# A change to a kernel

A Trainium2 kernel in raw Bass. Each change is traced through the code before it is run; then its result is given, and at the end why.

## The inputs

From the reference program:

~~~python
D_MODEL = 1024
BATCH = 1
SEQ = 2048
DEPTH = 1
DEC_BATCH = 8
DEC_SEQ = 4
PAST_LEN = 2048
PAGE_SIZE = 128
D_MIX = D_MODEL
N_GROUPS = 4
GROUP_W = D_MIX // N_GROUPS
HEAD_DIM = 64
FOX_HEADS = GROUP_W // HEAD_DIM
HGRN_HEADS = GROUP_W // HEAD_DIM
HGRN_CHUNK = 64
NSA_HEADS = GROUP_W // HEAD_DIM
NSA_KV_ROWS = 6
NSA_CMP_BLOCK = 32
NSA_SEL_BLOCK = 64
NSA_TOPK = 16
NSA_WINDOW = 512
LRU_WIDTH = GROUP_W
LRU_BLOCKS = 4
LRU_CONV = 4
LRU_C = 8.0
MEM_LEN = 256
XA_HEADS = 4
XA_HEAD_DIM = 64
D_FF = 4 * D_MODEL
Q_BLOCK = 128
N_NORMS = 6
EPS = 1e-6
NEG_BIG = -1e30
SEL_FORCED = 1e9
SEL_INVALID = -1e9
LB_FLOOR = 1e-30
SPLIT_SIZES = (GROUP_W, GROUP_W, GROUP_W, FOX_HEADS,
               GROUP_W, GROUP_W, GROUP_W, GROUP_W,
               GROUP_W, NSA_KV_ROWS * HEAD_DIM, 3 * NSA_HEADS,
               LRU_WIDTH, LRU_WIDTH)
D_PROJ = sum(SPLIT_SIZES)
kernel_name = 'hymba_fox_hgrn2_nsa_rglru_step'
F32 = jnp.float32
~~~

The reference program's inputs, by name, type and shape:

~~~text
x_prompt: float32 [1, 2048, 1024]
mem_prompt: float32 [1, 256, 1024]
x_sample: float32 [8, 4, 1024]
cache_fox_kv: float32 [1, 160, 128, 2, 4, 64]
cache_fox_logf: float32 [1, 160, 128, 4]
cache_nsa_kv: float32 [1, 160, 128, 4, 64]
state_nsa_win: float32 [1, 8, 512, 2, 64]
state_hgrn: float32 [1, 8, 4, 64, 64]
state_lru_h: float32 [1, 8, 256]
state_lru_conv: float32 [1, 8, 3, 256]
cache_xa_kv: float32 [1, 8, 256, 2, 4, 64]
page_table: int32 [8, 16]
w_in: float32 [1, 1024, 2960]
b_fox_f: float32 [1, 4]
hgrn_lower: float32 [1, 256]
nsa_cmp_w: float32 [1, 2, 32, 64]
lru_conv_w: float32 [1, 4, 256]
lru_conv_b: float32 [1, 256]
lru_wa: float32 [1, 4, 64, 64]
lru_ba: float32 [1, 256]
lru_wx: float32 [1, 4, 64, 64]
lru_bx: float32 [1, 256]
lru_lambda: float32 [1, 256]
g_mix: float32 [1, 1024]
w_out: float32 [1, 1024, 1024]
g_mem: float32 [1, 1024]
xa_wq: float32 [1, 1024, 256]
xa_wkv: float32 [1, 1024, 512]
xa_wo: float32 [1, 256, 1024]
w_ff1: float32 [1, 1024, 4096]
w_ff2: float32 [1, 4096, 1024]
norms: float32 [1, 6, 1024]
~~~

## The kernel

This version passes the check below. Parts that the changes do not touch are left out, as marked.

~~~python
from contextlib import ExitStack
import concourse.bass as bass
from concourse import mybir
F32 = mybir.dt.float32
I32 = mybir.dt.int32
ALU = mybir.AluOpType
ACT = mybir.ActivationFunctionType
AX = mybir.AxisListType
D = 1024
L = 2048
NB, NT = 8, 4
TS = NB * NT
T = L + TS
# ... lines 14 to 16 left out
HD = 64
NH = 4
GW = 256
FF = 4096
MEM = 256
WIN = 512
P = 128
KC = D // P
TB = 512
NBLK = L // TB
TILES = TB // P
# ... lines 28 to 53 left out
LN_EXP = "natural_log_exp_and_others"
# ... lines 55 to 62 left out
        done = self.ctx.__exit__(*a)
# ... lines 64 to 67 left out
        Room.zeroed = self.owned
        return done
    def sb(self, name, shape, dt=F32):
        return self.ctx.enter_context(self.nc.sbuf_tensor(f"{self.tag}_{name}", shape, dt))
    def ps(self, name, shape, dt=F32):
        return self.ctx.enter_context(self.nc.psum_tensor(f"{self.tag}_{name}", shape, dt))
    def sem(self, name):
        self.owned.append(self.nc.alloc_semaphore(f"{self.tag}_{name}"))
        return self.owned[-1]
    def pool_sem(self, name):
        return self.nc.alloc_semaphore(f"{self.tag}_{name}")
    def pool_sems(self, name, n):
        return [self.pool_sem(f"{name}{k}") for k in range(n)]
    def sems(self, name, n):
        return [self.sem(f"{name}{k}") for k in range(n)]
    def block(self):
        return self.ctx.enter_context(self.nc.Block())
def bc(ap, axis, n):
    ap = ap.unsqueeze(axis)
    return ap.broadcast_to([n if k == axis else s for k, s in enumerate(ap.shape)])
def hold(engine, passed, sem, value):
    engine.wait_ge(sem, value)
    engine.sem_inc(passed, 1)
# ... lines 91 to 93 left out
        block = r.block()
# ... lines 95 to 114 left out
        def _(dve):
            nc.vector.memset(K["pairones"][:], 0.0).then_inc(zeroed, 1)
            dve.wait_ge(zeroed, 1)
            nc.vector.memset(K["pairones"][0:HD, 0:HD], 1.0)
            nc.vector.memset(K["pairones"][HD:P, HD:P], 1.0)
# ... lines 120 to 140 left out
        for g, (kind, _) in enumerate(PROJ):
# ... lines 142 to 163 left out
    last = first_of[0, 5]
# ... lines 165 to 179 left out
        xn = r.sb("xn", [P, 2, D])
        squares = r.sb("squares", [P, D])
        ss, lnss, rstd = r.sb("ss", [P, 2]), r.sb("lnss", [P, 2]), r.sb("rstd", [P, 2])
# ... lines 183 to 194 left out
        p_turn = r.ps("turn", [P, KC * P])
        p_mm = r.ps("mm", [P, 4, 512])
        p_tr = r.ps("tr", [P, 2, 512])
        consts, small_loaded, small_split = r.sem("consts"), r.sem("small_loaded"), r.sem("small_split")
        x_loaded, w_loaded = r.pool_sems("x_loaded", 3), r.pool_sems("w_loaded", NR)
        ss_done, ln_done, rstd_done = r.sem("ss_done"), r.sem("ln_done"), r.sem("rstd_done")
        xn_done, turned, hf_done, hi_done, lo_done = (r.sem(n) for n in ("xn_done", "turned", "hf_done", "hi_done", "lo_done"))
# ... lines 202 to 207 left out
        block = r.block()
# ... lines 209 to 425 left out
            def normalise(t):
                n, rows = prep_n[t], rows_of(t)
                dve.wait_ge(rstd_done, n + 1)
                if n >= 2:
                    dve.wait_ge(turned, n - 1)
                v.tensor_scalar(xn[0:rows, n % 2, :], x[0:rows, n % 3, :], rstd[0:rows, n % 2:n % 2 + 1], None,
                                ALU.mult).then_inc(xn_done, 1)
# ... lines 433 to 601 left out
    def __init__(self, engine, sem, i=0, per=0):
        self.engine, self.sem, self.start, self.per, self.n = engine, sem, i * per, per, 0
# ... lines 604 to 623 left out
    step(v.scalar_tensor_tensor(out=work, in0=imp, scalar=0.0, in1=off, op0=ALU.is_lt, op1=ALU.max))
    step.closed(v.tensor_single_scalar(bias_out, work, NEG, ALU.mult), passed)
def stage_select(nc, I, O, S, K):
    PAIR = 2
# ... lines 628 to 631 left out
        bias = r.sb("bias", [16, 1])
# ... lines 633 to 647 left out
        p_s = r.ps("p_s", [P, 2, 512])
        p_t = r.ps("p_t", [P, PAIR, 512])
        p_b = r.ps("p_b", [P, 512])
        p_o = r.ps("p_o", [P, PAIR, 512])
        p_l = r.ps("p_l", [P, 512])
        loaded, biased, absd, expd_g, lnd, lsd, summed, zero = (r.sem(n) for n in (
            "loaded", "biased", "absd", "exp_g", "ln", "logsig", "summed", "zero"))
        gated, lf_turned, lf_out, g_stored = (r.sem(n) for n in ("gated", "lf_turned", "lf_out", "g_stored"))
        ready, w_turned, prepared, masks, steps = (r.sem(n) for n in ("ready", "w_turned", "prepared", "masks", "steps"))
        q_loaded, scored, shifted, expd, probs, turned, copied, o_done, o_out = (
            r.sem(n) for n in ("q_loaded", "scored", "shifted", "exp", "probs", "turned", "copied", "o_done", "o_out"))
        b_stored, o_stored = r.sems("b_stored", 2), r.sems("o_stored", 2)
        block = r.block()
# ... lines 661 to 726 left out
                    nc.tensor.transpose(p_b[0:NSEL, u * P:(u + 1) * P], sbias[:, i % 2, u, :], K["ident"][:])
                    for h in range(NH):
                        last = nc.tensor.transpose(p_t[0:NCMP, u, h * P:(h + 1) * P], e[:, i % 2, u, h, :], K["ident"][:])
                last.then_inc(turned, 1)
            def weigh(i):
                pe.wait_ge(copied, 2 * i + 2)
                if i:
                    pe.wait_ge(o_out, i)
                for u in range(PAIR):
                    last = mm(p_o[0:HD, u, :], vc[:, HD:P], pT[:, i % 2, u, :], start=True, stop=True)
                last.then_inc(o_done, 1)
            pe.wait_ge(ready, 48)
            nc.tensor.transpose(p_t[:, 0, 0:32], w_rows[:], K["ident"][0:32, 0:32]).then_inc(w_turned, 1)
            pe.wait_ge(prepared, 1)
            nc.tensor.transpose(p_t[0:NCMP, 1, 0:P], kvT[:], K["ident"][:]).then_inc(w_turned, 1)
# ... lines 742 to 770 left out
            def take(i):
                act.wait_ge(turned, i + 1)
                if i >= 2:
                    act.wait_ge(b_stored[i % 2], 16 * (i // 2))
                    act.wait_ge(o_done, i - 1)
                s_.activation(bT[:, i % 2, :], p_b[0:NSEL, 0:PAIR * P], ACT.Copy).then_inc(copied, 1)
                s_.activation(pT[:, i % 2, :, :], p_t[0:NCMP, :, :], ACT.Copy).then_inc(copied, 1)
# ... lines 778 to 877 left out
    steps = []
# ... lines 879 to 903 left out
        self.steps = [plan_scores(kind == "win") for kind, _ in JOBS]
# ... lines 905 to 918 left out
        for first, second in self.chunks:
# ... lines 920 to 936 left out
def stage_attend(nc, I, O, S, K):
# ... lines 938 to 940 left out
    with Room(nc, "att") as r:
# ... lines 942 to 949 left out
        m, mm, mT = r.sb("m", [P, 32]), r.sb("mm", [P, 2, 2, 16]), r.sb("mT", [64, P], F32R)
        mh = r.sb("mh", [P, 2, 16], F32R)
        c_raw, c_hi, c_lo = r.sb("c_raw", [64, P]), r.sb("c_hi", [64, P], F32R), r.sb("c_lo", [64, P], F32R)
        ident, tri, low = (r.sb(n, [P, P], F32R) for n in ("ident_r", "tri_r", "low_r"))
        p, p_o = r.ps("p", [P, 7, TB]), r.ps("p_o", [P, TB])
# ... lines 955 to 960 left out
        scored, expd, masked, summed0, summed1, pv = (r.sem(n) for n in ("scored", "exp", "masked", "summed0", "summed1", "pv"))
        d_mm, ln_done, rec_done, o_out = (r.sem(n) for n in ("d_mm", "ln_done", "rec_done", "o_out"))
        stored = r.sems("stored", 2)
        block = r.block()
# ... lines 965 to 1007 left out
        def _(pool):
# ... lines 1009 to 1025 left out
            def mask(a, n):
# ... lines 1027 to 1029 left out
                G = plan.step0[a] + n
# ... lines 1031 to 1040 left out
            def accumulate(a, n):
                j, _, x0, x1, _, name, first, _ = plan.steps[a][n]
                G = plan.step0[a] + n
# ... lines 1044 to 1156 left out
        def _(pe):
            mmul = nc.tensor.matmul
            def score(a, n, h):
                j, kt, x0, x1, _, _, _, _ = plan.steps[a][n]
                G = plan.step0[a] + n
# ... lines 1162 to 1200 left out
            def turn(a):
                u = plan.piece0[a] + len(plan.pieces[a])
                pe.wait_ge(m_ready, a + 1)
                wait_piece_bank(a, u)
                nc.tensor.transpose(p[0:64, piece_bank(a, u), 0:P], mm[:].rearrange("p h l t -> p (h l t)"), K["ident"][:]
                                    ).then_inc(pieced, 1)
            def weigh(a, n):
                j, kt, x0, x1, _, _, first, final = plan.steps[a][n]
                G = plan.step0[a] + n
# ... lines 1210 to 1247 left out
        def _(act):
# ... lines 1249 to 1266 left out
            def exponent(a, n, h):
                _, _, x0, x1, _, _, _, _ = plan.steps[a][n]
                G = plan.step0[a] + n
                act.wait_ge(scored, 2 * G + h + 1)
                if G >= NE // 2:
                    act.wait_ge(pv, G - NE // 2 + 1)
                    act.wait_ge(summed1 if h else summed0, G - NE // 2 + 1)
                s_.activation(e[:, (2 * G + h) % NE, x0:x1], p[:, score_at[2 * G + h] % 4, x0:x1], ACT.Exp).then_inc(expd, 1)
            def reciprocal(b):
                act.wait_ge(d_mm, b + 1)
                act.wait_ge(o_out, b)
                s_.activation(rec[:], p[:, sum_at[b] % 4, :], ACT.Ln).then_inc(ln_done, 1)
                act.wait_ge(ln_done, b + 1)
                s_.activation(rec[:], rec[:], ACT.Exp, scale=-1.0).then_inc(rec_done, 1)
# ... lines 1281 to 1300 left out
        def _(dve):
# ... lines 1302 to 1332 left out
            def rows(a):
                u = plan.piece0[a] + len(plan.pieces[a])
                dve.wait_ge(pieced, u + 1)
                if a:
                    dve.wait_ge(m_row, 64 * a)
                step(w.tensor_single_scalar(mT[:], p[0:64, piece_bank(a, u), 0:P], -1.0, ALU.mult))
                dve.sem_inc(reduced, 1)
                dve.sem_inc(m_turned, 1)
            def accumulate(a, n):
                j, _, x0, x1, _, name, first, _ = plan.steps[a][n]
                G = plan.step0[a] + n
# ... lines 1344 to 1421 left out
        step = Steps(dve, vs)
# ... lines 1423 to 1429 left out
        step(v.scalar_tensor_tensor(out=a[:], in0=z[:], scalar=-1.0, in1=z[:], op0=ALU.mult, op1=ALU.max))
# ... lines 1431 to 1433 left out
        step(v.scalar_tensor_tensor(out=a[:], in0=z[:], scalar=0.0, in1=a[:], op0=ALU.min, op1=ALU.subtract))
# ... lines 1435 to 1452 left out
        step = Steps(act, as_)
# ... lines 1454 to 1477 left out
        a, tmp = r.sb("a", [P, 3, 2, TB]), r.sb("tmp", [P, 2, TB])
# ... lines 1479 to 1488 left out
        sq, rs = r.sb("sq", [P, 2, TB]), r.sb("rs", [P, 2, TB])
# ... lines 1490 to 1493 left out
        p_t, p_on = r.ps("p_t", [P, 512]), r.ps("p_on", [P, 512])
        p_o, p_n = p_on[:, 0:2 * P].rearrange("p (c t) -> p c t", c=2), p_on[:, 2 * P:]
        z_loaded, v_loaded, consts, masks = r.sems("z_loaded", 4), r.sems("v_loaded", 2), r.sem("consts"), r.sem("masks")
        steps, act_steps, bounds_dve, bounds_act = (r.sem(n) for n in ("steps", "act_steps", "bounds_dve", "bounds_act"))
# ... lines 1498 to 1500 left out
        paired, masked, updated, su, o_done, o_out = (r.sem(n) for n in (
            "paired", "masked", "updated", "su", "o_done", "o_out"))
        sqd, summed, lnd, rsd, normed, o_stored = (r.sem(n) for n in ("sqd", "summed", "lnd", "rsd", "normed", "o_stored"))
        stored = r.sem("stored")
        block = r.block()
# ... lines 1506 to 1715 left out
            def norm(k):
                dve.wait_ge(rsd, k + 1)
                step(w.tensor_tensor(o[:, k % 2], o[:, k % 2], rs[:], ALU.mult))
                w.tensor_tensor(o[:, k % 2], o[:, k % 2], z[:, k % 4, 2], ALU.mult).then_inc(normed, 1)
# ... lines 1720 to 1796 left out
                    last = nc.tensor.transpose(p_t[:, c * P:(c + 1) * P], ex[:, u, NL, c, :], K["ident"][:])
# ... lines 1798 to 1816 left out
def stage_lru(nc, I, O, S, K):
    NCOL = 416
    NP_ = T // NCOL
# ... lines 1820 to 1825 left out
        rows, cols = r.sb("rows", [NROWS, GW]), r.sb("cols", [P, 2, NROWS])
# ... lines 1827 to 1829 left out
        p_g, p_t, p_f = r.ps("p_g", [P, 4, 512]), r.ps("p_t", [P, 512]), r.ps("p_f", [P, 512])
        x_loaded, xs_loaded, g_loaded = r.sems("x_loaded", 2), r.sems("xs_loaded", 2), r.sems("g_loaded", 2)
        rows_loaded, w_loaded, zeroed = r.sem("rows_loaded"), r.sem("w_loaded"), r.sem("zeroed")
        turned, vs, as_ = r.sem("turned"), r.sem("steps_dve"), r.sem("steps_act")
# ... lines 1834 to 1837 left out
        fin_ready, fin_turned, fin_out, y_done, stored = (r.sem(n) for n in (
            "fin_ready", "fin_turned", "fin_out", "y_done", "stored"))
        block = r.block()
# ... lines 1841 to 1856 left out
                last = nc.tensor.transpose(p_t[:, c * P:c * P + NROWS], rows[:, c * P:(c + 1) * P], K["ident"][0:NROWS, 0:NROWS])
# ... lines 1858 to 1871 left out
                last = nc.tensor.transpose(p_f[0:NFIN, c * P:(c + 1) * P], fin[:, c, :], K["ident"][:])
# ... lines 1873 to 2007 left out
        def _(sp):
            sp.dma_start(x[:], I["mem_prompt"].rearrange("(t p) d -> p t d", p=P)).then_inc(loaded, 16)
            sp.dma_start(gain[:], I["g_mem"].rearrange("(c p) -> p c", p=P), allow_slow_non_contiguous=True).then_inc(loaded, 16)
            sp.dma_start(w[:], I["xa_wkv"].rearrange("(c p) n -> p c n", p=P)).then_inc(loaded, 16)
            sp.wait_ge(out, 2)
            sp.dma_start(O["xa_kv_p"].rearrange("(t p) n -> p t n", p=P), z[:]).then_inc(stored, 16)
            sp.dma_start(S["xa_k"].rearrange("(c p) m -> p c m", p=P), kT[:]).then_inc(stored, 16)
            sp.wait_ge(stored, 32)
        @block.scalar
        def _(act):
            nc.scalar.preload_act_table_set(LN_EXP)
            step = Steps(act, rstd)
            act.wait_ge(loaded, 48)
            for t in range(MT):
                last = nc.scalar.activation(squares[:], x[:, t, :], ACT.Square, accum_out=ss[:, t:t + 1])
                step(last)
            step(nc.scalar.activation(ss[:], ss[:], ACT.Ln, scale=1.0 / D, bias=K["eps"][:]))
            step(nc.scalar.activation(ss[:], ss[:], ACT.Exp, scale=-0.5))
# ... lines 2026 to 2056 left out
def stage_residual(nc, I, O, S, K, tag, weight, n_in, source, residual, result, g_post, g_next, mix=False, wq=False,
                   keep_h=False):
    with Room(nc, tag) as r:
# ... lines 2060 to 2085 left out
        if mix:
# ... lines 2087 to 2091 left out
            rs = r.sb("rs", [P, 3, TB])
            combined, squared, summed, ln_g, rs_done, made, m_steps = (r.sem(n) for n in (
# ... lines 2094 to 2097 left out
        passed, passed_pool = r.sem("passed"), r.sem("passed_pool")
# ... lines 2099 to 2105 left out
        def _(pool):
# ... lines 2107 to 2122 left out
            def loads(i, rows, nt, width, following):
                for t in range(nt):
# ... lines 2125 to 2128 left out
                    src = residual(tile, nt > 1)
# ... lines 2130 to 2138 left out
        def _(sp):
# ... lines 2140 to 2143 left out
            if g_next is not None:
                sp.dma_start(gnext[:], I["norms"][g_next].rearrange("(c p) -> p c", p=P),
                             allow_slow_non_contiguous=True).then_inc(loaded, 16)
# ... lines 2147 to 2182 left out
        def _(act):
            nc.scalar.preload_act_table_set(LN_EXP)
            s = nc.scalar
            def norm(i, rows, src, t, k, sem):
                step = Steps(act, s_act)
                step.start = nsteps_before(i, t, k)
                step(s.activation(squares[0:rows, :], src, ACT.Square, accum_out=ss[0:rows, t, k:k + 1]))
                step(s.activation(ss[0:rows, t, k:k + 1], ss[0:rows, t, k:k + 1], ACT.Ln, scale=1.0 / D,
                                  bias=K["eps"][0:rows, :]))
                s.activation(ss[0:rows, t, k:k + 1], ss[0:rows, t, k:k + 1], ACT.Exp, scale=-0.5).then_inc(sem, 1)
# ... lines 2193 to 2200 left out
            def scale_groups(i, width):
                act.wait_ge(made, i + 1)
                for g in range(3):
                    act.wait_ge(summed, 3 * i + g + 1)
                    s.activation(rs[:, g, 0:width], p_r[:, g % 2, 0:width], ACT.Ln, scale=1.0 / GW,
                                 bias=K["eps"][:]).then_inc(ln_g, 1)
# ... lines 2207 to 2231 left out
        def _(dve):
# ... lines 2233 to 2247 left out
            def body(i, rows, nt, width, following):
# ... lines 2249 to 2259 left out
                def post(t):
                    dve.wait_ge(x_done, 4 * i + t)
                    dve.wait_ge(rstd1, 4 * i + t + 1)
                    v.scalar_tensor_tensor(out=tmp[0:rows, :], in0=p_y[0:rows, t % 2, :], scalar=ss[0:rows, t, 0:1],
                                           in1=gpost[0:rows, :], op0=ALU.mult, op1=ALU.mult).then_inc(posted, 1)
                    dve.wait_ge(x_loaded[t], 16 * (i + 1))
                    dve.wait_ge(posted, 2 + 4 * i + t + 1)
                    v.tensor_tensor(x[0:rows, t, :], x[0:rows, t, :], tmp[0:rows, :], ALU.add).then_inc(x_done, 1)
                def normalise(t):
                    dve.wait_ge(rstd2, 4 * i + t + 1)
                    dve.wait_ge(turned, 2 + 4 * i + t + 1)
                    v.tensor_scalar(xn[0:rows, t % 2, :], x[0:rows, t, :], ss[0:rows, t, 1:2], None,
                                    ALU.mult).then_inc(xn_done, 1)
                def take(t):
                    dve.wait_ge(turned, 4 + 4 * i + t + 1)
                    if t == 0 and keep_h:
                        dve.wait_ge(h_stored, 16 * (i + 1))
                    v.tensor_tensor(hT[:, :, t * P:t * P + rows],
                                    p_turn[:].rearrange("p (c q) -> p c q", c=KC)[:, :, 0:rows],
                                    bc(gnext[:], 2, rows), ALU.mult).then_inc(hT_done, 1)
# ... lines 2280 to 2294 left out
        def _(pe):
            mm = nc.tensor.matmul
            pe.sem_inc(y_mm, 4)
            if g_next is not None:
                pe.sem_inc(turned, 4)
            def sum_groups(i, width, p_r_wait):
                pe.wait_ge(squared, i + 1)
                pe.wait_ge(q_out, p_r_wait)
                for g in range(3):
# ... lines 2304 to 2308 left out
                    last.then_inc(summed, 1)
            if mix:
                sum_groups(0, TB, 2)
            def body(i, rows, nt, width, following):
                if mix:
                    pe.wait_ge(made, 1 + i + 1)
                def turn(t):
                    pe.wait_ge(xn_done, 4 + 4 * i + t + 1)
                    pe.wait_ge(hT_done, 4 * i + t + 1)
                    for c in range(KC):
                        last = nc.tensor.transpose(p_turn[:, c * P:c * P + rows], xn[0:rows, t % 2, c * P:(c + 1) * P],
                                                   K["ident"][0:rows, 0:rows])
                    last.then_inc(turned, 1)
                for t in range(nt):
                    if not mix:
                        per = (TILES // 2) * 16
                        pe.wait_ge(y_loaded[t % 2], per * i + 16 * (t // 2 + 1))
                    pe.wait_ge(posted, 4 * i + t + 1)
                    for c in range(n_in):
                        if t == 0 and c % per_load == 0:
                            pe.wait_ge(w_loaded[c // per_load], 16)
                        lhsT = y[:, c, t * P:t * P + rows] if mix else y[:, t % 2, c, 0:rows]
                        for n in range(2):
                            last = mm(p_y[0:rows, t % 2, n * 512:(n + 1) * 512], lhsT, w[:, c, n * 512:(n + 1) * 512],
                                      start=(c == 0), stop=(c == n_in - 1))
                    last.then_inc(y_mm, 1)
                    if t and g_next is not None:
                        turn(t - 1)
                if mix and following:
                    sum_groups(*following, 2 * i + 2)
                if g_next is not None:
                    turn(nt - 1)
                if wq:
                    pe.wait_ge(ln_g, 3 * i + (6 if following else 3))
                    pe.wait_ge(hT_done, 1 + 4 * i + nt)
                    pe.wait_ge(wq_loaded, 16)
                    for n in range(2):
                        for c in range(KC):
                            last = mm(p_r[:, n, 0:width], wqs[:, c, n * P:(n + 1) * P], hT[:, c, 0:width],
                                      start=(c == 0), stop=(c == KC - 1))
                        last.then_inc(q_mm, 1)
# ... lines 2350 to 2468 stand in the diff
    UN = UA + 2 * UB
    NU = UN * NBLK
    LAST = NBLK - 1
    NY = 3
    AHEAD = NY - 1
    with Room(nc, "ff") as r:
        y = r.sb("y", [P, NF, TB])
        yh, yl = r.sb("yh", [P, NY, TB], F32R), r.sb("yl", [P, NY, TB], F32R)
# ... lines 2477 to 2482 left out
        gpost = r.sb("gpost", [P, D])
        squares, tail = r.sb("squares", [P, TB]), r.sb("tail", [P, TB])
        ss = r.sb("ss", [P, TILES + 1, 3])
# ... lines 2486 to 2489 left out
        p = r.ps("p", [P, 8, TB])
        w_loaded, consts = r.sems("w_loaded", 2), r.sem("consts")
        h_loaded, x_loaded, s_loaded = r.pool_sems("h_loaded", 2), r.pool_sem("x_loaded"), r.pool_sem("s_loaded")
# ... lines 2493 to 2497 left out
        b0_mm, b0_out, b1_mm, rstd_done, finished = (r.sem(n) for n in ("b0_mm", "b0_out", "b1_mm", "rstd", "finished"))
# ... lines 2499 to 2527 left out
        def _(pool):
# ... lines 2529 to 2535 left out
            def load_h(i):
                for c in range(KC):
# ... lines 2538 to 2540 left out
                    pool.dma_start(h_raw[:, n % 2, :], S["h3"][c * P:(c + 1) * P, i * TB:(i + 1) * TB]).then_inc(h_loaded[n % 2], 16)
            load_h(0)
            pool.dma_start(hs_raw[:], S["h3"][:, L:T].rearrange("(c p) t -> p c t", p=P)).then_inc(s_loaded, 16)
            for i in range(NBLK):
# ... lines 2545 to 2547 left out
                for t in range(TILES):
                    at = i * TB + t * P
                    pool.dma_start(x_tile(t), S["x2"][at:at + P, :].rearrange("p (c n) -> p c n", c=2)).then_inc(x_loaded, 16)
                if i == LAST:
                    pool.dma_start(x_tile(TILES, TS), S["x2"][L:T, :].rearrange("p (c n) -> p c n", c=2)).then_inc(x_loaded, 16)
# ... lines 2553 to 2560 left out
        def _(sp):
            for U in range(NU):
# ... lines 2563 to 2567 left out
                if j < UA:
                    src = I["w_ff1"][:, 256 * j:256 * (j + 1)].rearrange("(c p) n -> p c n", p=P)
                    dst = w_raw[:, U % 2, :].rearrange("p (c n) -> p c n", n=256)
                else:
                    half, q = (j - UA) // UB, (j - UA) % UB
                    k0 = min(order_k(half, q))
                    src = I["w_ff2"][k0 * P:(k0 + 4) * P, half * 512:(half + 1) * 512].rearrange("(k p) n -> p k n", p=P)
# ... lines 2575 to 2871 left out
def stage_sample(nc, I, O, S, K, kind):
    C = CACHES[kind]
# ... lines 2874 to 2878 left out
    SLOT = min(2, NG)
# ... lines 2880 to 3079 left out
                def score(g):
                    pe.wait_ge(kT_done, SLOT + NG * b + g + 1)
                    pe.wait_ge(qb_done, b + 1)
                    for c in range(H2):
                        last = mm(p_s[:, g, 0:width], qb[:, c * P:(c + 1) * P], kT[:, g % 2, c, :], start=False,
                                  stop=False, skip_group_check=True)
                    last.then_inc(scored, 1)
# ... lines 3087 to 3329 left out
def stage_sample_fox(nc, I, O, S, K):
    SLOTS, G, NG = 3, 4, NPAGE // 4
# ... lines 3332 to 3510 left out
            def exponent(b):
                act.wait_ge(maxed, b + 1)
                a.activation(s[:, b % 2, :], s[:, b % 2, :], ACT.Exp, bias=m[:, b % 2:b % 2 + 1],
                             accum_out=d[:, b % 2:b % 2 + 1]).then_inc(expd, 1)
# ... lines 3515 to 3577 left out
            def maximum(b):
                v.tensor_copy(s[:, b % 2, PAST:], snew[:]).then_inc(added_new, 1)
                dve.wait_ge(added, NG * (b + 1))
                dve.wait_ge(added_new, b + 1)
                step(v.tensor_reduce(top[:, b % 2:b % 2 + 1], s[:, b % 2, :], AX.X, ALU.max))
                v.tensor_single_scalar(m[:, b % 2:b % 2 + 1], top[:, b % 2:b % 2 + 1], -1.0, ALU.mult).then_inc(maxed, 1)
# ... lines 3584 to 3616 left out
def stage_sample_nsa(nc, I, O, S, K):
# ... lines 3618 to 3620 left out
    with Room(nc, "smp_nsa") as r:
# ... lines 3622 to 3725 left out
            def score(b, g):
                pe.wait_ge(k_done, 2 * b + g + 1)
                for half in range(2):
                    rows = slice(half * HD, (half + 1) * HD)
                    last = mm(p_s[quarter(b), 2 * g + half, :], qz[rows, b, :, :].rearrange("d u r -> d (u r)"), kT[rows, g, :],
                              start=b % 2 == 0, stop=b % 2 == 1)
                last.then_inc(scored, 1)
# ... lines 3733 to 3876 left out
        def _(dve):
# ... lines 3878 to 3902 left out
            def maximum(x, k, done):
                top, neg, total, inv = m[k]
                step(v.tensor_reduce(top[:], x, AX.X, ALU.max))
                v.tensor_single_scalar(neg[:], top[:], -1.0, ALU.mult).then_inc(done, 1)
            def normalise(x, k, expd, done):
                top, neg, total, inv = m[k]
                dve.wait_ge(expd, 1)
                step(v.reciprocal(inv[:], total[:]))
                v.tensor_scalar(x, x, inv[:], None, ALU.mult).then_inc(done, 1)
# ... lines 3912 to 3955 left out
            def take(done, src, dst, out_done):
                dve.wait_ge(done, 1)
                for e in range(2):
                    last = v.tensor_copy(dst[:].rearrange("d h (i e t) -> d e i h t", e=2, t=NT)[:, e],
                                         src.rearrange("d (i w) -> d i w", w=2 * TS)[:, :, 48 * e:48 * e + ROW].rearrange(
                                             "d i (h t) -> d i h t", t=NT))
                last.then_inc(out_done, 1)
# ... lines 3963 to 3970 left out
def stage_sample_hgrn(nc, I, O, S, K):
    levels = (2, 1)
    NL = len(levels)
    with Room(nc, "smp_hgrn") as r:
# ... lines 3975 to 3977 left out
        tmp = r.sb("tmp", [P, 2, TS])
# ... lines 3979 to 3996 left out
        p_t = r.ps("p_t", [P, 512])
# ... lines 3998 to 4001 left out
        loaded, masks, steps, to_act, from_act, to_pe, from_pe, done, stored = (r.sem(n) for n in (
# ... lines 4003 to 4006 left out
        def _(sp):
# ... lines 4008 to 4010 left out
            sp.dma_start(low[:], I["hgrn_lower"].rearrange("(c p) -> p c", p=P),
                         allow_slow_non_contiguous=True).then_inc(loaded, 16)
            sp.dma_start(gain[:], I["g_mix"][GW:2 * GW].rearrange("(c p) -> p c", p=P),
                         allow_slow_non_contiguous=True).then_inc(loaded, 16)
# ... lines 4015 to 4046 left out
        def _(act):
# ... lines 4048 to 4056 left out
            step(s.activation(eb[:], p_r[:, 0:2 * TS].rearrange("p (c t) -> p c t", c=2), ACT.Ln, scale=1.0 / HD,
                              bias=K["eps"][:]))
# ... lines 4059 to 4061 left out
        def _(dve):
# ... lines 4063 to 4103 left out
            dve.sem_inc(done, 1)
# ... lines 4105 to 4107 left out
            dve.sem_inc(done, 1)
        @block.tensor
        def _(pe):
            mm = nc.tensor.matmul
            pe.wait_ge(to_pe, 1)
            for c in range(2):
                nc.tensor.transpose(p_t[0:TS, c * P:(c + 1) * P], ex[:, NL, c, :], K["ident"][:])
# ... lines 4115 to 4129 left out
                       qb[h:h + HD, c, k * NT:(k + 1) * NT], start=True, stop=True)
                last = mm(p_u[h:h + HD, c, :].rearrange("p (b v) -> p b v", v=HD), kdT[:, n * HD:(n + 1) * HD],
                          vm[:, :, n * HD:(n + 1) * HD], start=True, stop=True)
            last.then_inc(from_pe, 1)
            pe.wait_ge(to_pe, 3)
            mm(p_r[:, 0:2 * TS], K["pairones"][:], sq[:].rearrange("p c t -> p (c t)"), start=True,
               stop=True).then_inc(from_pe, 1)
def stage_mix(nc, I, O, S, K):
    stage_residual(nc, I, O, S, K, "mix", "w_out", 8, None,
# ... lines 4139 to 4146 stand in the diff
    "state_nsa_win": (NB, WIN, 2 * HD), "state_hgrn": (NB, NH, HD, HD), "state_lru_h": (NB, GW),
    "state_lru_conv": (NB, 3, GW), "cache_xa_kv": (NB, MEM, 2 * GW), "page_table": (1, NB * NPAGE),
    "w_in": (D, C_END), "b_fox_f": (NH,), "hgrn_lower": (GW,), "nsa_cmp_w": (2, 32, HD), "lru_conv_w": (4, GW),
    "lru_conv_b": (GW,), "lru_wa": (4, HD, HD), "lru_ba": (GW,), "lru_wx": (4, HD, HD), "lru_bx": (GW,),
    "lru_lambda": (GW,), "g_mix": (D,), "w_out": (D, D), "g_mem": (D,), "xa_wq": (D, GW), "xa_wkv": (D, 2 * GW),
    "xa_wo": (GW, D), "w_ff1": (D, FF), "w_ff2": (FF, D), "norms": (6, D),
}
OUTS = [
    ("y_prompt", (L, D), (1, L, D)), ("y_sample", (TS, D), (NB, NT, D)),
# ... lines 4156 to 4158 left out
    ("lru_conv_p", (3, GW), (1, 1, 3, GW)), ("xa_kv_p", (MEM, 512), (1, 1, MEM, 2, NH, HD)),
# ... lines 4160 to 4164 left out
SCRATCH = {
    "feat": (R_END, T), "hgrn_v": (T, GW), "win_kv": (T, 2 * HD), "group": (G_END, T), "sel_bias": (32, L),
    "x1": (T, D), "x2": (T, D), "h3": (D, T), "xa_k": (GW, MEM), "xa_q": (GW, T), "xa_o": (GW, T), "gates": (16, T), "keyc": (NH, L),
# ... lines 4168 to 4172 left out
def program(nc, I, O, S, stages):
    with ExitStack() as ctx:
        K = {}
        Room.zeroed = []
        for n in ("ident", "ones", "pairones", "tri_kq", "tri_qk", "low_kq", "low_qk"):
            K[n] = ctx.enter_context(nc.sbuf_tensor(n, [P, P], F32))
        K["eps"] = ctx.enter_context(nc.sbuf_tensor("eps", [P, 1], F32))
# ... lines 4180 to 4182 left out
def kernel(**inputs):
# ... lines 4184 to 4192 left out
    for name, shape, _ in OUTS:
        O[name] = nc.dram_tensor(f"out_{name}", shape, F32, kind="ExternalOutput").ap()
# ... lines 4195 to 4199 left out
~~~

## The check

Each version is built for the chip and then run in the instruction-level simulator with its race detector on. The run must end, and the outputs must be finite and agree with the reference within bounds. A version can fail by a data race, a semaphore race, a deadlock, NaN or inf, wrong values, a read of memory that it has not written, or a refusal by the build. The simulator fills memory that was never written with NaN and refuses most reads of bytes that still belong to an earlier tile. The race detector takes semaphore waits and drains, with what follows from them, as order. Queue order serves between TensorE's matmuls and transposes, except in the row-tile case below; on another engine it does not order a compute instruction's write after an earlier compute instruction's read, whatever the distance. It also counts as data races, when nothing orders them, two engines on one PSUM bank and 32-partition quadrant, reads included; two matmuls from different row tiles of one tiling mode into one bank and quadrant; and two Pool instructions in which different Q7 cores both read or both write the same 16 partitions, the cores being counted from each operand's start partition. A wait on an engine's compute instruction covers its earlier compute instructions. Most reads of SBUF or PSUM bytes last written under another tensor's name are refused, padding included.

## Change 1, to the kernel above

~~~diff
--- before.py
+++ after.py
@@ -2350,119 +2350,123 @@
             both(pe, body)
 def stage_cross(nc, I, O, S, K):
     MT = MEM // P
+    NT_ = L // P
     ORDER = (0, 2, 1, 3)
     with Room(nc, "xa") as r:
-        kT = r.sb("kT", [P, 2, MEM])
-        v = r.sb("v", [P, MT, GW])
-        q = r.sb("q", [P, 2, 2, TB])
-        e = r.sb("e", [P, 2, NH, MEM])
-        m = r.sb("m", [P, 2, NH])
-        d = r.sb("d", [P, 2, NH])
-        rd = r.sb("rd", [P, 2, NH])
-        eT = r.sb("eT", [P, NH * MT, TB])
-        o = r.sb("o", [P, 2, TB])
-        p_s = r.ps("p_s", [P, 2, NH * MEM])
-        p_t = r.ps("p_t", [P, 1024])
-        p_o = r.ps("p_o", [P, 2, TB])
-        loaded, q_loaded = r.sem("loaded"), r.pool_sems("q_loaded", 2)
-        passed, passed_pool, passed_pe = r.sem("passed"), r.sem("passed_pool"), r.sem("passed_pe")
-        scored, maxed, expd, summed, weighed, turned, copied, o_mm, o_out, stored = (
-            r.sem(n) for n in ("scored", "maxed", "expd", "summed", "weighed", "turned", "copied", "o_mm", "o_out", "stored"))
+        kT, v = r.sb("kT", [P, 2, MEM]), r.sb("v", [P, MT, GW])
+        q, o = r.sb("q", [P, NBLK, 2, TB]), r.sb("o", [P, NBLK, 2, TB])
+        e, eT = r.sb("e", [P, 2, NH, MEM]), r.sb("eT", [P, 2, NH * MT, TB])
+        top, m, d, rd = (r.sb(n, [P, 2, NH]) for n in ("top", "m", "d", "rd"))
+        p_s, p_t, p_o = r.ps("p_s", [P, 2, NH * MEM]), r.ps("p_t", [P, 1024]), r.ps("p_o", [P, 2, TB])
+        loaded, q_loaded = r.sem("loaded"), r.sems("q_loaded", NBLK)
+        steps, scored, maxed, expd, weighed, turned, copied, o_mm, o_out, stored = (r.sem(n) for n in (
+            "steps", "scored", "maxed", "expd", "weighed", "turned", "copied", "o_mm", "o_out", "stored"))
         block = r.block()
-        @block.gpsimd
-        def _(pool):
-            with pool.Fori(0, NBLK // 2) as i:
-                for u in range(2):
-                    hold(pool, passed_pool, o_mm, 2 * i + u + 1)
-                    pool.dma_start(q[:, u, :, :], S["xa_q"][:, bass.ds(i * 2 * TB + u * TB, TB)].rearrange(
-                        "(c p) t -> p c t", p=P)).then_inc(q_loaded[u], 16)
         @block.sync
         def _(sp):
             sp.dma_start(kT[:], S["xa_k"].rearrange("(c p) m -> p c m", p=P)).then_inc(loaded, 16)
-            sp.dma_start(v[:], O["xa_kv_p"][:, GW:2 * GW].rearrange("(t p) n -> p t n", p=P)).then_inc(loaded, 16)
-            sp.sem_inc(stored, 16)
-            with sp.Fori(0, NBLK) as i:
-                hold(sp, passed, o_out, i + 1)
-                sp.dma_start(S["xa_o"][:, bass.ds(i * TB, TB)].rearrange("(c p) t -> p c t", p=P), o[:]).then_inc(stored, 16)
-            sp.wait_ge(stored, 16 * (NBLK + 1))
+            for k in range(NBLK):
+                sp.dma_start(q[:, k, :, :], S["xa_q"][:, k * TB:(k + 1) * TB].rearrange("(c p) t -> p c t", p=P)
+                             ).then_inc(q_loaded[k], 16)
+                if k == 0:
+                    sp.dma_start(v[:], O["xa_kv_p"][:, GW:2 * GW].rearrange("(t p) n -> p t n", p=P)).then_inc(loaded, 16)
+            for k in range(NBLK):
+                sp.wait_ge(o_out, k + 1)
+                sp.dma_start(S["xa_o"][:, k * TB:(k + 1) * TB].rearrange("(c p) t -> p c t", p=P), o[:, k, :, :]
+                             ).then_inc(stored, 16)
+            sp.wait_ge(stored, 16 * NBLK)
         @block.tensor
         def _(pe):
             mm = nc.tensor.matmul
-            pe.sem_inc(o_mm, 2)
-            pe.wait_ge(loaded, 32)
-            with pe.Fori(0, NBLK // 2) as i:
-                for u in range(2):
-                    blk = 2 * i + u
-                    pe.wait_ge(q_loaded[u], 16 * i + 16)
-                    def score(t):
-                        n = 4 * blk + t
-                        pe.wait_ge(weighed, n + 1)
-                        for n, h in enumerate(ORDER):
-                            half = HD * (h % 2)
-                            last = mm(p_s[:, t % 2, n * MEM:(n + 1) * MEM],
-                                      q[half:half + HD, u, h // 2, t * P:(t + 1) * P], kT[half:half + HD, h // 2, :],
-                                      start=True, stop=True)
-                        last.then_inc(scored, 1)
-                    def turn(t):
-                        n = 4 * blk + t
-                        pe.wait_ge(weighed, 2 + n + 1)
-                        pe.wait_ge(copied, n + 1)
-                        for h in range(NH):
-                            for c in range(MT):
-                                last = nc.tensor.transpose(p_t[:, (h * MT + c) * P:(h * MT + c + 1) * P],
-                                                           e[:, t % 2, h, c * P:(c + 1) * P], K["ident"][:])
-                        last.then_inc(turned, 1)
-                    score(0)
-                    for t in range(TILES):
-                        if t + 1 < TILES:
-                            score(t + 1)
-                        turn(t)
-                    hold(pe, passed_pe, copied, 1 + 4 * blk + 4)
+            def score(n):
+                if n % TILES == 0:
+                    pe.wait_ge(q_loaded[n // TILES], 16)
+                if n >= 2:
+                    pe.wait_ge(expd, n - 1)
+                at = slice((n % TILES) * P, (n % TILES + 1) * P)
+                for k, h in enumerate(ORDER):
+                    half = HD * (h % 2)
+                    last = mm(p_s[:, n % 2, k * MEM:(k + 1) * MEM], q[half:half + HD, n // TILES, h // 2, at],
+                              kT[half:half + HD, h // 2, :], start=True, stop=True)
+                last.then_inc(scored, 1)
+            def turn(n):
+                pe.wait_ge(weighed, n + 1)
+                if n:
+                    pe.wait_ge(copied, n)
+                for h in range(NH):
+                    for c in range(MT):
+                        last = nc.tensor.transpose(p_t[:, (h * MT + c) * P:(h * MT + c + 1) * P],
+                                                   e[:, n % 2, h, c * P:(c + 1) * P], K["ident"][:])
+                last.then_inc(turned, 1)
+            def values(k):
+                pe.wait_ge(copied, TILES * (k + 1))
+                if k:
+                    pe.wait_ge(o_out, k)
+                for c in range(MT):
                     for n, h in enumerate(ORDER):
                         half = HD * (h % 2)
-                        for c in range(MT):
-                            last = mm(p_o[half:half + HD, h // 2, :], v[:, c, h * HD:(h + 1) * HD], eT[:, n * MT + c, :],
-                                      start=(c == 0), stop=(c == MT - 1))
-                    last.then_inc(o_mm, 1)
+                        last = mm(p_o[half:half + HD, h // 2, :], v[:, c, h * HD:(h + 1) * HD], eT[:, k % 2, n * MT + c, :],
+                                  start=(c == 0), stop=(c == MT - 1))
+                last.then_inc(o_mm, 1)
+            pe.wait_ge(loaded, 32)
+            score(0)
+            score(1)
+            for n in range(NT_):
+                if n + 2 < NT_:
+                    score(n + 2)
+                turn(n)
+                if n % TILES == 0 and n:
+                    values(n // TILES - 1)
+            values(NBLK - 1)
         @block.scalar
         def _(act):
             nc.scalar.preload_act_table_set(LN_EXP)
             s = nc.scalar
-            act.sem_inc(copied, 1)
-            with act.Fori(0, NBLK) as i:
-                for t in range(TILES):
-                    n = 4 * i + t
-                    act.wait_ge(maxed, n + 1)
-                    for h in range(NH):
-                        last = s.activation(e[:, t % 2, h, :], p_s[:, t % 2, h * MEM:(h + 1) * MEM], ACT.Exp,
-                                            bias=m[:, t % 2, h:h + 1], accum_out=d[:, t % 2, h:h + 1])
-                    last.then_inc(expd, 1)
-                    if t:
-                        act.wait_ge(turned, n)
-                        act.wait_ge(o_mm, 2 + i)
-                        s.activation(eT[:, :, (t - 1) * P:t * P], p_t[:].rearrange("p (a q) -> p a q", q=P),
-                                     ACT.Copy).then_inc(copied, 1)
-                act.wait_ge(turned, 4 * i + 4)
-                s.activation(eT[:, :, 3 * P:4 * P], p_t[:].rearrange("p (a q) -> p a q", q=P), ACT.Copy).then_inc(copied, 1)
+            def exponent(n):
+                act.wait_ge(maxed, n + 1)
+                if n >= 2:
+                    act.wait_ge(turned, n - 1)
+                for h in range(NH):
+                    last = s.activation(e[:, n % 2, h, :], p_s[:, n % 2, h * MEM:(h + 1) * MEM], ACT.Exp,
+                                        bias=m[:, n % 2, h:h + 1], accum_out=d[:, n % 2, h:h + 1])
+                last.then_inc(expd, 1)
+            def copy(n):
+                k, t = n // TILES, n % TILES
+                act.wait_ge(turned, n + 1)
+                if k >= 2:
+                    act.wait_ge(o_mm, k - 1)
+                s.activation(eT[:, k % 2, :, t * P:(t + 1) * P], p_t[:].rearrange("p (a q) -> p a q", q=P),
+                             ACT.Copy).then_inc(copied, 1)
+            exponent(0)
+            for n in range(NT_):
+                if n + 1 < NT_:
+                    exponent(n + 1)
+                copy(n)
         @block.vector
         def _(dve):
             w = nc.vector
-            dve.sem_inc(weighed, 2)
-            with dve.Fori(0, NBLK) as i:
-                for t in range(TILES):
-                    n = 4 * i + t
-                    dve.wait_ge(scored, n + 1)
-                    w.tensor_reduce(rd[:, t % 2, :], p_s[:, t % 2, :].rearrange("p (h m) -> p h m", h=NH), AX.X,
-                                    ALU.max).then_inc(summed, 1)
-                    dve.wait_ge(summed, 2 * n + 1)
-                    w.tensor_single_scalar(m[:, t % 2, :], rd[:, t % 2, :], -1.0, ALU.mult).then_inc(maxed, 1)
-                    dve.wait_ge(expd, n + 1)
-                    w.reciprocal(rd[:, t % 2, :], d[:, t % 2, :]).then_inc(summed, 1)
-                    dve.wait_ge(summed, 2 * n + 2)
-                    w.tensor_tensor(e[:, t % 2], e[:, t % 2], bc(rd[:, t % 2, :], 2, MEM), ALU.mult).then_inc(weighed, 1)
-                dve.wait_ge(o_mm, 2 + i + 1)
-                dve.wait_ge(stored, 16 * i + 16)
-                w.tensor_copy(o[:], p_o[:]).then_inc(o_out, 1)
+            step = Steps(dve, steps)
+            def maximum(n):
+                dve.wait_ge(scored, n + 1)
+                if n >= 2:
+                    dve.wait_ge(expd, n - 1)
+                step(w.tensor_reduce(top[:, n % 2, :], p_s[:, n % 2, :].rearrange("p (h m) -> p h m", h=NH), AX.X, ALU.max))
+                w.tensor_single_scalar(m[:, n % 2, :], top[:, n % 2, :], -1.0, ALU.mult).then_inc(maxed, 1)
+            def weigh(n):
+                dve.wait_ge(expd, n + 1)
+                step(w.reciprocal(rd[:, n % 2, :], d[:, n % 2, :]))
+                w.tensor_tensor(e[:, n % 2], e[:, n % 2], bc(rd[:, n % 2, :], 2, MEM), ALU.mult).then_inc(weighed, 1)
+            def take(k):
+                dve.wait_ge(o_mm, k + 1)
+                w.tensor_copy(o[:, k, :, :], p_o[:]).then_inc(o_out, 1)
+            maximum(0)
+            for n in range(NT_):
+                if n + 1 < NT_:
+                    maximum(n + 1)
+                weigh(n)
+                if n % TILES == 2 and n >= TILES:
+                    take(n // TILES - 1)
+            take(NBLK - 1)
 def stage_ff(nc, I, O, S, K):
     NF = FF // P
     UA, UB = NF // 2, NF // 4
@@ -4139,8 +4143,145 @@
                    lambda tile, prompt: I["x_prompt"][tile, :] if prompt else I["x_sample"],
                    lambda tile, prompt: S["x1"][tile, :], 1, 2, mix=True, wq=True)
 def stage_cross_out(nc, I, O, S, K):
-    stage_residual(nc, I, O, S, K, "cross", "xa_wo", 2, S["xa_o"],
-                   lambda tile, prompt: S["x1"][tile, :], lambda tile, prompt: S["x2"][tile, :], 3, 4, keep_h=True)
+    N = L // P + 1
+    XR = 6
+    with Room(nc, "cross") as r:
+        w, gpost, gnext = r.sb("w", [P, 2, D]), r.sb("gpost", [P, D]), r.sb("gnext", [P, KC])
+        x, y = r.sb("x", [P, XR, D]), r.sb("y", [P, 2, 2, TB])
+        tmp, xn, squares = r.sb("tmp", [P, 2, D]), r.sb("xn", [P, 2, D]), r.sb("squares", [P, D])
+        hT, ss = r.sb("hT", [P, 2, KC, TB]), r.sb("ss", [P, 2, XR])
+        p_y, p_turn = r.ps("p_y", [P, 2, D]), r.ps("p_turn", [P, 2, KC * P])
+        w_loaded, g_loaded = r.sem("w_loaded"), r.sem("g_loaded")
+        y_loaded, x_loaded, x_stored = r.sems("y_loaded", 2), r.pool_sems("x_loaded", XR), r.sems("x_stored", XR)
+        s_act, y_mm, rstd1, posted, x_done, rstd2, xn_done, turned, hT_done = (r.sem(n) for n in (
+            "steps_act", "y_mm", "rstd1", "posted", "x_done", "rstd2", "xn_done", "turned", "hT_done"))
+        h_stored = r.sems("h_stored", 2)
+        block = r.block()
+        def rows(n):
+            return P if n < N - 1 else TS
+        def tile(n):
+            return slice(n * P, n * P + rows(n))
+        @block.gpsimd
+        def _(pool):
+            for n in range(N):
+                if n >= XR:
+                    pool.wait_ge(x_stored[n % XR], 16 * (n // XR))
+                    pool.wait_ge(xn_done, n - XR + 1)
+                pool.dma_start(x[0:rows(n), n % XR, :], S["x1"][tile(n), :]).then_inc(x_loaded[n % XR], 16)
+        @block.sync
+        def _(sp):
+            def load(k):
+                if k <= NBLK:
+                    if k >= 2:
+                        sp.wait_ge(y_mm, TILES * (k - 1))
+                    at = slice(k * TB, min((k + 1) * TB, T))
+                    sp.dma_start(y[:, k % 2, :, 0:at.stop - at.start], S["xa_o"][:, at].rearrange("(c p) t -> p c t", p=P)
+                                 ).then_inc(y_loaded[k % 2], 16)
+            load(0)
+            sp.dma_start(w[:], I["xa_wo"].rearrange("(c p) n -> p c n", p=P)).then_inc(w_loaded, 16)
+            sp.dma_start(gpost[:], I["norms"][3].partition_broadcast(P)).then_inc(g_loaded, 16)
+            sp.dma_start(gnext[:], I["norms"][4].rearrange("(c p) -> p c", p=P), allow_slow_non_contiguous=True).then_inc(g_loaded, 16)
+            load(1)
+            for n in range(N):
+                sp.wait_ge(x_done, n + 1)
+                sp.dma_start(S["x2"][tile(n), :], x[0:rows(n), n % XR, :]).then_inc(x_stored[n % XR], 16)
+                k = n // TILES
+                if n % TILES == 1 and k:
+                    load(k + 1)
+                    sp.wait_ge(hT_done, TILES * k)
+                    sp.dma_start(S["h3"][:, (k - 1) * TB:k * TB].rearrange("(c p) t -> p c t", p=P), hT[:, (k - 1) % 2, :, :]
+                                 ).then_inc(h_stored[(k - 1) % 2], 16)
+            for k in range(NBLK - 1, NBLK + 1):
+                at = slice(k * TB, min((k + 1) * TB, T))
+                sp.wait_ge(hT_done, min(TILES * (k + 1), N))
+                sp.dma_start(S["h3"][:, at].rearrange("(c p) t -> p c t", p=P), hT[:, k % 2, :, 0:at.stop - at.start]
+                             ).then_inc(h_stored[k % 2], 16)
+            for s in range(XR):
+                sp.wait_ge(x_stored[s], 16 * ((N - 1 - s) // XR + 1))
+            for s in range(2):
+                sp.wait_ge(h_stored[s], 16 * ((NBLK - s) // 2 + 1))
+        @block.tensor
+        def _(pe):
+            mm = nc.tensor.matmul
+            def product(n):
+                k, t = n // TILES, n % TILES
+                if t == 0:
+                    pe.wait_ge(y_loaded[k % 2], 16 * (k // 2 + 1))
+                if n >= 2:
+                    pe.wait_ge(posted, n - 1)
+                for c in range(2):
+                    for half in range(2):
+                        last = mm(p_y[0:rows(n), n % 2, half * 512:(half + 1) * 512], y[:, k % 2, c, t * P:t * P + rows(n)],
+                                  w[:, c, half * 512:(half + 1) * 512], start=(c == 0), stop=(c == 1))
+                last.then_inc(y_mm, 1)
+            def turn(n):
+                pe.wait_ge(xn_done, n + 1)
+                if n >= 2:
+                    pe.wait_ge(hT_done, n - 1)
+                for c in range(KC):
+                    last = nc.tensor.transpose(p_turn[:, n % 2, c * P:c * P + rows(n)], xn[0:rows(n), n % 2, c * P:(c + 1) * P],
+                                               K["ident"][0:rows(n), 0:rows(n)])
+                last.then_inc(turned, 1)
+            pe.wait_ge(w_loaded, 16)
+            product(0)
+            product(1)
+            for n in range(N):
+                if n + 2 < N:
+                    product(n + 2)
+                turn(n)
+        @block.scalar
+        def _(act):
+            nc.scalar.preload_act_table_set(LN_EXP)
+            s = nc.scalar
+            step = Steps(act, s_act)
+            def norm(n, which, src, done):
+                rstd = ss[0:rows(n), which, n % XR:n % XR + 1]
+                step(s.activation(squares[0:rows(n), :], src, ACT.Square, accum_out=rstd))
+                step(s.activation(rstd, rstd, ACT.Ln, scale=1.0 / D, bias=K["eps"][0:rows(n), :]))
+                s.activation(rstd, rstd, ACT.Exp, scale=-0.5).then_inc(done, 1)
+            def first(n):
+                act.wait_ge(y_mm, n + 1)
+                norm(n, 0, p_y[0:rows(n), n % 2, :], rstd1)
+            first(0)
+            for n in range(N):
+                if n + 1 < N:
+                    first(n + 1)
+                act.wait_ge(x_done, n + 1)
+                norm(n, 1, x[0:rows(n), n % XR, :], rstd2)
+        @block.vector
+        def _(dve):
+            v = nc.vector
+            def post(n):
+                rs = rows(n)
+                dve.wait_ge(rstd1, n + 1)
+                v.scalar_tensor_tensor(out=tmp[0:rs, n % 2, :], in0=p_y[0:rs, n % 2, :], scalar=ss[0:rs, 0, n % XR:n % XR + 1],
+                                       in1=gpost[0:rs, :], op0=ALU.mult, op1=ALU.mult).then_inc(posted, 1)
+                dve.wait_ge(x_loaded[n % XR], 16 * (n // XR + 1))
+                dve.wait_ge(posted, n + 1)
+                v.tensor_tensor(x[0:rs, n % XR, :], x[0:rs, n % XR, :], tmp[0:rs, n % 2, :], ALU.add).then_inc(x_done, 1)
+            def normalise(n):
+                dve.wait_ge(rstd2, n + 1)
+                if n >= 2:
+                    dve.wait_ge(turned, n - 1)
+                v.tensor_scalar(xn[0:rows(n), n % 2, :], x[0:rows(n), n % XR, :], ss[0:rows(n), 1, n % XR:n % XR + 1], None,
+                                ALU.mult).then_inc(xn_done, 1)
+            def take(n):
+                k, t = n // TILES, n % TILES
+                dve.wait_ge(turned, n + 1)
+                if t == 0 and k >= 2:
+                    dve.wait_ge(h_stored[k % 2], 16 * (k // 2))
+                v.tensor_tensor(hT[:, k % 2, :, t * P:t * P + rows(n)],
+                                p_turn[:, n % 2, :].rearrange("p (c q) -> p c q", c=KC)[:, :, 0:rows(n)],
+                                bc(gnext[:], 2, rows(n)), ALU.mult).then_inc(hT_done, 1)
+            dve.wait_ge(g_loaded, 32)
+            post(0)
+            for n in range(N):
+                if n + 1 < N:
+                    post(n + 1)
+                normalise(n)
+                if n:
+                    take(n - 1)
+            take(N - 1)
 INS = {
     "x_prompt": (L, D), "mem_prompt": (MEM, D), "x_sample": (TS, D),
     "cache_fox_kv": (160, PAGE, 2 * GW), "cache_fox_logf": (160, PAGE, NH), "cache_nsa_kv": (160, PAGE, 4 * HD),
~~~

### Trace

1. The diff, in order.
 - stage_cross buffers: `q` and `o` gain a slot per block, `eT` gains two slots and `top` is new. `p_s`, `p_t`, `p_o` keep their shapes. `q_loaded` becomes four `r.sems`; `steps` replaces `summed`; the `passed*` semaphores go.
 - stage_cross queues: gpsimd is dropped and sync loads `q`. The dynamic loops become Python loops over 16 tiles with `score`, `turn`, `values`, `exponent`, `copy`, `maximum`, `weigh`, `take`.
 - stage_cross_out: a room of its own replaces the `stage_residual` call. It has 17 tiles, six `x` slots, two slots each of `y`, `tmp`, `xn`, `hT`, `p_y`, `p_turn`, and new semaphores.

2. Space. `p_s` takes 4 banks, `p_t` 2 and `p_o` 2, which is 8. In cross, `p_y` takes 4 and `p_turn` 4, which is 8. SBUF in cross is about 96 KiB (`hT` 32, `x` 24, the rest 8 or less each); in xa about 76 KiB. Both are far below the roughly 208 KiB the Trainium skill gives as usable on its SBUF page.

3. `score(n)` and row tiles. ORDER is (0,2,1,3). Heads 0 and 2 use rows 0:64 and write columns 0:512 of the slot, one bank; heads 1 and 3 use rows 64:128 and write the other bank. Each bank keeps one row tile on every trip. For n=2, `pe.wait_ge(expd, n - 1)` asks for 1, so `exponent(0)` has read slot 0. `maximum(0)` read it before that through `maxed`. No bank of `p_s` is shared by two engines without order between them.

4. `values(k)` now has c outside and heads inside. Does a second open group clear the first? The starts go to (partitions 0:64, bank 0), (0:64, bank 1), (64:128, bank 0), (64:128, bank 1). The skill's PSUM page puts a zero region at bank times written quadrants and calls groups in different quadrants of one bank independent. These four regions are disjoint, so the c=1 matmuls add correctly. K is 128 throughout, so there is one row tile. The position `n * MT + c` matches the `(h * MT + c)` layout that `turn` writes from positions in `e`.

5. Reuse on ACT and PE in xa.
 - `exponent(n)` waits `turned` n-1: `turn(n-2)` has read `e`, and since that waited `weighed` n-1, `weigh(n-2)` is finished with `d` and `rd`.
 - `turn(n)` waits `copied` n before rewriting `p_t`.
 - `copy(8)` has k=2 and waits `o_mm` 1, so `values(0)` is done with eT slot 0.
 - `values(1)` waits `o_out` 1 before overwriting `p_o`.

6. Write after read on DVE, where queue order does not serve.
 - `top` slot: `maximum(n)` rewrites what `maximum(n-2)` read. That reader raises `maxed`; `exponent(n-2)` follows it; `expd` n-1 is awaited. Ordered. The same wait covers `m`.
 - `rd` slot: the reader in `weigh(n-2)` raises `weighed`, then `turn(n-2)`, then `exponent(n)`, then the `expd` n+1 that `weigh(n)` awaits. Ordered.
 - Between reduce and negate, and between reciprocal and multiply, `step(...)` stands. The body of Steps is left out, but printed uses such as `step(v.reciprocal(inv[:], total[:]))` before a dependent read show its role.

7. Does xa deadlock? Start: scores 0 and 1; `maximum(0)`; `exponent(0)`; `maximum(1)`; `weigh(0)`; `exponent(1)`; PE runs `score(2)` on expd 1, then `turn(0)`; ACT runs `copy(0)`. Middle: PE n=4 does `score(6)`, `turn(4)`, `values(0)`; DVE n=6 does `maximum(7)`, needing `score(7)` from PE n=5, then `weigh(6)`, `take(0)`. `values(1)` at PE n=8 needs that take, and DVE needs nothing from PE n=8 to reach it. End: `take(2)` at n=14, `values(2)` at PE n=12; `values(3)` waits copied 16 and o_out 3; `take(3)` follows. Everything closes.

8. xa DMAs. Each `q_loaded[k]` has one increment of 16. `loaded` 32 means both transfers are complete. `stored` 64 is the full total of four. Moving `q_loaded` to `r.sems` fits loads issued from sync. No wait can be met by a partial mixture.

9. cross, `x` slots. Load n=6 waits `x_stored[0]` 16 and `xn_done` 1. The store has read tile 0, and `normalise(0)` waited `rstd2`, so ACT has read it too. Load 12 waits 32 and 7. Final counts: s=4 has tiles 4, 10, 16, and 12//6+1 is 3; s=5 has 11//6+1 = 2. They agree. `x_loaded` comes from Pool and is in `pool_sems`.

10. cross, `y` and `hT`. `load(2)` at sp n=5 waits `y_mm` 4; `load(3)` at 9 waits 8; `load(4)` at 13 waits 12 and brings 32 columns. `product(8)` waits `y_loaded[0]` 32 and `product(16)` waits 48. `take(8)` waits `h_stored[0]` 16, `take(12)` `h_stored[1]` 16, `take(16)` `h_stored[0]` 32; the stores stand at sp 5, 9, 13. Blocks 3 and 4 are stored last after hT_done 16 and 17. Final `h_stored` counts of 48 and 32 match three and two stores.

11. cross deadlock. Sp n=5 waits x_done 6, given by `post(5)` at DVE n=4, then hT_done 4 from `take(3)` in the same trip, which needs `turn(3)` at PE n=3. PE is held at n=6 by `product(8)` only afterwards. Sp n=13 waits hT_done 12, `take(11)` at DVE n=12, which needs `post(13)`; tile 13 needs the store of tile 7, already issued. No cycle.

12. cross, DVE and ACT reuse.
 - `tmp`: `post(n)` rewrites what the add in `post(n-2)` read. That add raises `x_done`, ACT then raises `rstd2` n-1, and `normalise(n-2)` awaited it before `post(n)` is issued. Ordered.
 - `p_y`: `product(n)` waits `posted` n-1, and ACT's read comes before via `rstd1`.
 - `ss` columns repeat every six tiles; `product(n)`'s posted wait covers row 0 and `x_done` n+1 covers DVE's earlier `normalise(n-6)` for row 1.
 - `squares` rewrites pass through `step`.
 - `xn` waits `turned` n-1 and `p_turn` waits `hT_done` n-1.

13. Operands. `post` and `take` each have one PSUM input, within the skill's limit for VectorE. Both SBUF inputs of the add start at partition 0. The last tile uses 32 rows and `ident[0:32, 0:32]`; `take(16)` reads only the 32 columns written per chunk. `gpost` and `gnext` are behind g_loaded 32, `w` behind w_loaded 16.

14. Weighing: no fault was found in either stage. The riskiest new access is `tmp` being rewritten in `post(n)`, closed by `dve.wait_ge(rstd2, n + 1)` in the earlier `normalise(n-2)`; next comes the interleaving in `values`, closed by the disjoint bank and quadrant regions. What remains open is unseen code: the body of Steps, and the order of the stages. The forecast is a pass.

Verdict before the run: it passes the check (chance of passing: 85 in 100).

### Result

The version passed the check. It also gave the right result on a Trainium2 chip.

## Why change 1 passed

A near version failed with a semaphore race:

~~~text
SemaphoreRace: DVE (I-25841) waits for semaphore $177 xa_stored >= 16, which can be met by SP (I-25267) (incremented it to 16) and also by SP (I-25269) (incremented it to 32): on hardware the wait may pass after either.
~~~

From that version to this one:

~~~diff
--- before.py
+++ after.py
@@ -2355,5 +2355,5 @@
     with Room(nc, "xa") as r:
         kT, v = r.sb("kT", [P, 2, MEM]), r.sb("v", [P, MT, GW])
-        q, o = r.sb("q", [P, NBLK, 2, TB]), r.sb("o", [P, 2, 2, TB])
+        q, o = r.sb("q", [P, NBLK, 2, TB]), r.sb("o", [P, NBLK, 2, TB])
         e, eT = r.sb("e", [P, 2, NH, MEM]), r.sb("eT", [P, 2, NH * MT, TB])
         top, m, d, rd = (r.sb(n, [P, 2, NH]) for n in ("top", "m", "d", "rd"))
@@ -2373,5 +2373,5 @@
             for k in range(NBLK):
                 sp.wait_ge(o_out, k + 1)
-                sp.dma_start(S["xa_o"][:, k * TB:(k + 1) * TB].rearrange("(c p) t -> p c t", p=P), o[:, k % 2, :, :]
+                sp.dma_start(S["xa_o"][:, k * TB:(k + 1) * TB].rearrange("(c p) t -> p c t", p=P), o[:, k, :, :]
                              ).then_inc(stored, 16)
             sp.wait_ge(stored, 16 * NBLK)
@@ -2459,7 +2459,5 @@
             def take(k):
                 dve.wait_ge(o_mm, k + 1)
-                if k >= 2:
-                    dve.wait_ge(stored, 16 * (k - 1))
-                w.tensor_copy(o[:, k % 2, :, :], p_o[:]).then_inc(o_out, 1)
+                w.tensor_copy(o[:, k, :, :], p_o[:]).then_inc(o_out, 1)
             maximum(0)
             for n in range(NT_):
@@ -4156,6 +4154,7 @@
         w_loaded, g_loaded = r.sem("w_loaded"), r.sem("g_loaded")
         y_loaded, x_loaded, x_stored = r.sems("y_loaded", 2), r.pool_sems("x_loaded", XR), r.sems("x_stored", XR)
-        s_act, y_mm, rstd1, posted, x_done, rstd2, xn_done, turned, hT_done, h_stored = (r.sem(n) for n in (
-            "steps_act", "y_mm", "rstd1", "posted", "x_done", "rstd2", "xn_done", "turned", "hT_done", "h_stored"))
+        s_act, y_mm, rstd1, posted, x_done, rstd2, xn_done, turned, hT_done = (r.sem(n) for n in (
+            "steps_act", "y_mm", "rstd1", "posted", "x_done", "rstd2", "xn_done", "turned", "hT_done"))
+        h_stored = r.sems("h_stored", 2)
         block = r.block()
         def rows(n):
@@ -4192,13 +4191,14 @@
                     sp.wait_ge(hT_done, TILES * k)
                     sp.dma_start(S["h3"][:, (k - 1) * TB:k * TB].rearrange("(c p) t -> p c t", p=P), hT[:, (k - 1) % 2, :, :]
-                                 ).then_inc(h_stored, 16)
+                                 ).then_inc(h_stored[(k - 1) % 2], 16)
             for k in range(NBLK - 1, NBLK + 1):
                 at = slice(k * TB, min((k + 1) * TB, T))
                 sp.wait_ge(hT_done, min(TILES * (k + 1), N))
                 sp.dma_start(S["h3"][:, at].rearrange("(c p) t -> p c t", p=P), hT[:, k % 2, :, 0:at.stop - at.start]
-                             ).then_inc(h_stored, 16)
+                             ).then_inc(h_stored[k % 2], 16)
             for s in range(XR):
                 sp.wait_ge(x_stored[s], 16 * ((N - 1 - s) // XR + 1))
-            sp.wait_ge(h_stored, 16 * (NBLK + 1))
+            for s in range(2):
+                sp.wait_ge(h_stored[s], 16 * ((NBLK - s) // 2 + 1))
         @block.tensor
         def _(pe):
@@ -4270,5 +4270,5 @@
                 dve.wait_ge(turned, n + 1)
                 if t == 0 and k >= 2:
-                    dve.wait_ge(h_stored, 16 * (k - 1))
+                    dve.wait_ge(h_stored[k % 2], 16 * (k // 2))
                 v.tensor_tensor(hT[:, k % 2, :, t * P:t * P + rows(n)],
                                 p_turn[:, n % 2, :].rearrange("p (c q) -> p c q", c=KC)[:, :, 0:rows(n)],
~~~

The fault that the message reports is a wait on a DMA semaphore while two stores counting on it can be in flight. In the near version `take(2)` ran `dve.wait_ge(stored, 16 * (k - 1))`, so `stored >= 16`. The second store waited only for `o_out` 2, not for `take(2)`, so both could be running. The message states that the wait can be met by I-25267 (to 16) and I-25269 (to 32), likely the stores of blocks 0 and 1. The deciding rule comes from the message and the Trainium skill's DMA page: with two DMAs sharing a semaphore, an early count may be filled by increments of the later one, before the first has fully landed.

Here `o` has `NBLK` slots, so `take(k)` writes `o[:, k, :, :]` once and needs no store wait. The only wait on `stored` is `sp.wait_ge(stored, 16 * NBLK)`, the full total.

The same shape stood in `h_stored`: `take(8)` waited for 16 while block 1's store, gated by `hT_done` 8, could be in flight. Now `h_stored[k % 2]` splits it: the next store on `h_stored[0]` is block 2's, gated by `hT_done` 12, which follows `take(8)`. The near run stopped at `stored`, so the `h_stored` race was not run alone.

The trace in hindsight. The forecast was right. Step 8 decided it: "`stored` 64 is the full total of four", with no intermediate wait. Step 10's counts recount correctly (`h_stored` 48 and 32; `take(8)` 16, `take(12)` 16, `take(16)` 32), but it never asked whether another store on the same semaphore could be in flight; the `hT_done` 12, 16 and 17 gates on the stores of blocks 2, 3 and 4 close that for `take(8)`, `take(12)` and `take(16)`. Step 6 rested on the left-out body of Steps, and steps 8 and 9 on left-out lines of Room for `r.sems` against `pool_sems`. The result settles the open doubts about Steps and stage order for this run.

To carry over. When stores are pipelined through reused slots, check for each intermediate wait whether a later DMA on that semaphore is ordered neither after the wait nor after the increments that the wait counts. A semaphore per slot, or a single wait for the full total, removes the ambiguity.
